# A change to a kernel

A Trainium2 kernel in Tile for eight cores. Each change is traced through the code before it is run; then its result is given, and at the end why.

## The inputs

From the reference program:

~~~python
D_MODEL = 1024
BATCH = 1
SEQ = 2048
DEPTH = 2
GRID_W = 64
CTX_LEN = 256
N_MIXERS = 2
BLK = 128
WINDOW = 128
ROPE_BASE = 10000.0
EPS = 1e-6
NEG_INF = -1e30
A_HEADS = 16
A_KV_HEADS = 4
A_GROUP = A_HEADS // A_KV_HEADS
A_HEAD_DIM = 64
A_WIDTH = A_HEADS * A_HEAD_DIM
A_KV_WIDTH = A_KV_HEADS * A_HEAD_DIM
A_IN = A_WIDTH + 2 * A_KV_WIDTH + A_WIDTH
B_HEADS = 16
B_NOPE = 64
B_ROPE = 32
B_V = 64
B_Q_RANK = 256
B_KV_RANK = 128
B_WIDTH = B_HEADS * B_V
B_IN = B_Q_RANK + B_KV_RANK + B_ROPE + B_WIDTH
kernel_name = "hybrid_swa_sink_mla_dit_prefix"
_drawn_inputs = setup_float32
def setup_float32(seed: int = 0) -> dict:
    key = jax.random.key(0)
    ks = jax.random.split(key, 24)
    f = jnp.float32
    D = D_MODEL
    def w(k, shape, fan_in):
        return jax.random.normal(k, shape, f) * fan_in ** -0.5
    def gain(k, n):
        return 1.0 + 0.02 * jax.random.normal(k, (n,), f)
    return {
        "x": jax.random.normal(ks[0], (BATCH, SEQ, D), f),
        "c": jax.random.normal(ks[1], (BATCH, D), f),
        "ctx": jax.random.normal(ks[2], (BATCH, CTX_LEN, D), f),
        "c_ctx": jax.random.normal(ks[3], (D,), f),
        "norm_g_0": gain(ks[4], D),
        "ada_w_0": w(ks[5], (D, 3 * D), D),
        "ada_b_0": 0.02 * jax.random.normal(ks[6], (3 * D,), f),
        "a_w_in_0": w(ks[7], (D, A_IN), D),
        "a_sinks_0": 0.5 * jax.random.normal(ks[8], (A_HEADS,), f),
        "a_w_o_0": w(ks[9], (A_WIDTH, D), A_WIDTH),
        "norm_g_1": gain(ks[10], D),
        "ada_w_1": w(ks[11], (D, 3 * D), D),
        "ada_b_1": 0.02 * jax.random.normal(ks[12], (3 * D,), f),
        "b_w_in_1": w(ks[13], (D, B_IN), D),
        "b_q_norm_1": gain(ks[14], B_Q_RANK),
        "b_w_uq_1": w(ks[15], (B_Q_RANK, B_HEADS * (B_NOPE + B_ROPE)), B_Q_RANK),
        "b_kv_norm_1": gain(ks[16], B_KV_RANK),
        "b_w_ukv_1": w(ks[17], (B_KV_RANK, B_HEADS * (B_NOPE + B_V)), B_KV_RANK),
        "b_w_o_1": w(ks[18], (B_WIDTH, D), B_WIDTH),
        "final_g": gain(ks[19], D),
    }
def setup_float32(seed=0):
    import zlib
    import numpy as np
    out = dict(_drawn_inputs(seed))
    spreads = {}
    factors = {'norm_g_0': 8.0,
     'ada_b_0': 3.583,
     'a_sinks_0': 8.0,
     'norm_g_1': 8.0,
     'ada_b_1': 4.819,
     'b_q_norm_1': 8.0,
     'b_kv_norm_1': 8.0,
     'final_g': 2.824}
    for name, (base, spread) in spreads.items():
        noise = np.random.default_rng([zlib.crc32(name.encode()), seed]).standard_normal(out[name].shape)
        drawn = base * np.exp(spread * noise) if base else spread * noise
        out[name] = __import__('jax').numpy.asarray(drawn.astype(out[name].dtype))
    for name, factor in factors.items():
        out[name] = (out[name] * factor).astype(out[name].dtype)
    return out
def setup_inputs():
    return {k: jnp.asarray(v).astype(jnp.bfloat16) for k, v in setup_float32(0).items()}
~~~

## The kernel

This version passes the check below. Parts that the changes do not touch are left out, as marked.

~~~python
import numpy as np
import ml_dtypes
import concourse.bass as bass
import concourse.tile as tile
from concourse import mybir
F16 = mybir.dt.float16
BF = mybir.dt.bfloat16
F32 = mybir.dt.float32
ACTF = mybir.ActivationFunctionType
ALU = mybir.AluOpType
AX = mybir.AxisListType
GROUPS = [list(range(8))]
# ... lines 13 to 25 left out
def _angles(rot_dim):
# ... lines 27 to 31 left out
    return np.concatenate([ar, ar, ac, ac], axis=-1)
def _tables():
# ... lines 34 to 66 left out
    tab_q = np.concatenate([cb.T, sb.T], axis=0)
    return dict(tab_a=tab_a, mask=mask.astype(bf), tab_k=tab_k, tab_q=tab_q.astype(np.float16))
def kernel(tc, ins, outs):
    nc = tc.nc
    V, A, G, T, S = nc.vector, nc.scalar, nc.gpsimd, nc.tensor, nc.sync
# ... lines 72 to 75 left out
    PSUM = bass.MemoryType.PSUM
    with (
        tc.tile_pool(name="k", bufs=1) as kp,
        tc.tile_pool(name="w", bufs=2) as wp,
        tc.tile_pool(name="ps", bufs=1, space=PSUM) as pp,
        tc.tile_pool(name="dr", bufs=1, space=bass.MemoryType.DRAM) as dp,
    ):
        A.preload_act_table_set("natural_log_exp_and_others")
        BANKS = dict(bk=6, po=1, fl=1)
        def acc(dt=F32, n=512, tag="bk"):
            return pp.tile([128, n], dt, tag=tag, name=tag, bufs=BANKS[tag])
# ... lines 87 to 89 left out
        S.dma_start(out=vec[0:8, :], in_=rows(ins["c"][0, :]))
# ... lines 91 to 93 left out
        S.dma_start(out=adaw[0][:], in_=ins["ada_w_0"][:, :].rearrange("(k p) c -> p k c", p=128))
# ... lines 95 to 108 left out
        G.memset(id32[:], 1.0)
        G.affine_select(out=id32[:], in_=id32[:], pattern=[[-1, 128]], compare_op=ALU.is_equal, fill=0.0, base=0, channel_multiplier=1)
        idbf = kp.tile([128, 128], BF, name="idbf")
        G.tensor_copy(idbf[:], id32[:])
        id16 = kp.tile([128, 128], F16, name="id16")
        G.tensor_copy(id16[:], id32[:])
        pair = kp.tile([128, 128], F32, name="pair")
        G.tensor_copy(pair[:, 0:64], id32[:, 0:64])
        G.tensor_tensor(out=pair[:, 0:64], in0=pair[:, 0:64], in1=id32[:, 64:128], op=ALU.add)
        G.tensor_copy(pair[:, 64:128], pair[:, 0:64])
        ehot = kp.tile([128, 128], F16, name="ehot")
        G.memset(ehot[:], 0.0)
        G.memset(ehot[0:1, :], 1.0)
        G.memset(ehot[64:65, :], 1.0)
# ... lines 123 to 130 left out
        def vec_part(i):
            c0, n = ((0, 11), (11, 14))[i]
            vps2 = acc(BF, 1024, "po")
            T.transpose(vps2[:, 0:n], vec2[i][:], idbf[0:n, 0:n])
            V.tensor_copy(vecT[:, c0:c0 + n], vps2[:, 0:n])
        ada = kp.tile([128, 2, 2, 24], F32, name="ada")
        modA = kp.tile([128, 2, 2, 8], F32, name="modA")
        am = [kp.tile([128, 3, 2], F32, name=f"am{l}") for l in range(2)]
        def ada_mm(l):
            ps_ = acc(tag="fl")
            for t in range(3):
                for k in range(8):
                    T.matmul(ps_[:, t * 4:t * 4 + 4], lhsT=adaw[l][:, k, t * 128:(t + 1) * 128],
                             rhs=scT[:, k].rearrange("p a b -> p (a b)"), start=k == 0, stop=k == 7)
            p4 = ps_[:, 0:12].rearrange("p (t a b) -> p t a b", a=2, b=2)
            V.tensor_tensor(out=am[l][:], in0=p4[:, :, 0, :],
                            in1=vecT[:, ro[f"ada_b_{l}"]:ro[f"ada_b_{l}"] + 3].unsqueeze(2).to_broadcast([128, 3, 2]), op=ALU.add)
            V.tensor_tensor(out=am[l][:], in0=p4[:, :, 1, :], in1=am[l][:], op=ALU.add)
        def ada_ex(l):
            aG = kp.tile([128, 8, 6], F32, name=f"aG{l}")
            with tc.collective(replica_groups=GROUPS, shared_outs=[aG[:]], sems=1) as cc:
                inc = cc.remote_dma_broadcast_einops(aG[:], am[l][:].rearrange("p a b -> p (a b)"), remote_sem=cc.sems[0],
                                                     repeat="R p f -> S p R f")
                cc.wait_inc(cc.sems[0], inc, acquire=[aG[:]])
            V.tensor_copy(ada[:, l].rearrange("p c (s t) -> p s t c", t=3), aG[:].rearrange("p s (t c) -> p s t c", t=3))
            gT = vecT[:, ro[f"norm_g_{l}"]:ro[f"norm_g_{l}"] + 8].unsqueeze(1).to_broadcast([128, 2, 8])
            V.scalar_tensor_tensor(modA[:, l], ada[:, l, :, 8:16], 1.0, gT, ALU.add, ALU.mult)
        with tc.manual_schedule(engines={mybir.EngineType.Activation, mybir.EngineType.DVE}):
            vps = acc(BF, 1024, "po")
            T.transpose(vps[:, 0:16], vec[:], idbf[0:16, 0:16])
# ... lines 161 to 171 left out
            vec_part(0)
            ada_mm(0)
# ... lines 174 to 185 left out
        ada_ex(0)
        win = ins["a_w_in_0"][:, :].rearrange("(k p) c -> p k c", p=128)
        for hf in range(4):
            S.dma_start(out=wkv[:, hf * 2:hf * 2 + 2, :], in_=win[:, hf * 2:hf * 2 + 2, 1024:1536])
        wq = wp.tile([128, 8, 1024], BF, tag="wbig", name="wq", bufs=3)
        V.tensor_copy(wq[:, 0, 0:1], modA[:, 0, 0, 0:1])
        V.tensor_copy(wq[:, 0, 512:513], modA[:, 0, 0, 0:1])
        for hf in range(2):
# ... lines 194 to 209 left out
        V.tensor_tensor(out=uc[:], in0=pyc[:, 0:256].rearrange("p (k c) -> p k c", k=8),
                        in1=modA[:, 0, 1, :].unsqueeze(2).to_broadcast([128, 8, 32]), op=ALU.mult)
        G.tensor_tensor(out=uc[:], in0=uc[:], in1=ada[:, 0, 1, 0:8].unsqueeze(2).to_broadcast([128, 8, 32]), op=ALU.add)
        G.tensor_copy(hi[:, :, 256:288], uc[:])
        G.tensor_tensor(out=lo[:, :, 256:288], in0=uc[:], in1=hi[:, :, 256:288], op=ALU.subtract)
        for kk in range(4):
# ... lines 216 to 222 left out
            for d in range(2):
                k = 2 * kk + d
                u_ = wp.tile([128, 256], F32, tag="sile", name="u", bufs=3)
                y_ = py_[:, d * 256:d * 256 + 256]
                if d == 0:
                    V.tensor_scalar(u_[:], y_, modA[:, 0, 0, k:k + 1], ada[:, 0, 0, k:k + 1], ALU.mult, ALU.add)
                    A.copy(hi[:, k, 0:256], u_[:])
                    G.tensor_tensor(out=lo[:, k, 0:256], in0=u_[:], in1=hi[:, k, 0:256], op=ALU.subtract)
                else:
                    A.activation(u_[:], y_, ACTF.Identity, scale=modA[:, 0, 0, k:k + 1], bias=ada[:, 0, 0, k:k + 1])
# ... lines 233 to 237 left out
        mask1 = kp.tile([128, 2, 640], BF, tag="m1", name="mask1")
        wg = wp.tile([128, 8, 1024], BF, tag="wbig", name="wg", bufs=3)
        for t_ in (taba[:, 0, 0:1], sinkr[:, 0:1], sinkq[:, 0, 0:1], sinkq[:, 0, 1:2], sinkq[:, 1, 0:1], sinkq[:, 1, 1:2],
                   mask1[:, 0, 0:1], wg[:, 0, 0:1], wg[:, 0, 512:513]):
            G.tensor_copy(t_, hi[:, 2, 0:1])
        S.dma_start(out=taba[:], in_=dr["tab_a"][bass.ds(pid, 1), :, :, :].rearrange("o p t c -> (o p) t c"))
        for nm, n in vparts[2:]:
            S.dma_start(out=vec2[1][ro[nm] - 11:ro[nm] - 11 + n, :], in_=rows(ins[nm][:]))
        S.dma_start(out=sinkr[:], in_=ins["a_sinks_0"][:].partition_broadcast(128))
# ... lines 247 to 250 left out
        S.dma_start(out=mask1[:], in_=dr["mask"][bass.ds(pid, 1), :, :, :].rearrange("o p t c -> (o p) t c"))
        for hf in range(2):
            S.dma_start(out=wg[:, :, hf * 512:(hf + 1) * 512], in_=win[:, :, 1536 + hf * 512:2048 + hf * 512])
        sinkb = kp.tile([128, 2, 4, 2], F32, name="sinkb")
        G.tensor_copy(sinkb[:].rearrange("p a i g -> p a g i"), sinkr[:].rearrange("p (a g i) -> p a g i", a=2, g=2))
        sinkqf = kp.tile([128, 2, 2], F32, name="sinkqf")
        G.tensor_copy(sinkqf[:], sinkq[:])
        shuf = [(i + 16) % 32 for i in range(32)]
        H = [slice(0, 64), slice(64, 128)]
# ... lines 260 to 263 left out
        for k in range(8):
            for t in range(2):
                for hl_, src in enumerate((hi, lo)):
                    T.matmul(pk[t][:, 0:288], lhsT=wkv[:, k, t * 128:(t + 1) * 128], rhs=src[:, k, :],
                             start=k == 0 and hl_ == 0, stop=k == 7 and hl_ == 1)
        for k in range(8):
# ... lines 270 to 275 stand in the diff
        def rope(dst_hi, dst_lo, s_, f_):
            t1 = wp.tile([128, 2, 256], F32, tag="t1", name="t1")
            t2 = wp.tile([128, 2, 256], F32, tag="t2", name="t2")
            V.stream_shuffle(t2[:], f_[:], shuf)
            G.tensor_tensor(out=t1[:], in0=f_[:], in1=taba[:, 0, :].unsqueeze(1).to_broadcast([128, 2, 256]), op=ALU.mult)
            V.tensor_tensor(out=t2[:], in0=t2[:], in1=taba[:, 1, :].unsqueeze(1).to_broadcast([128, 2, 256]), op=ALU.mult)
# ... lines 282 to 287 left out
        for t in range(2):
            A.copy(kf[:, t, :], pk[t][:, 0:256])
            A.copy(ks[:, t, 256:288], pk[t][:, 256:288])
        vown = kp.tile([128, 2, 256], F16, name="vown")
        rope(KN[:, :, 0, :], KN[:, :, 1, :], ks, kf)
        A.copy(vown[:], pv_[:].rearrange("p (b c) -> p b c", b=2))
# ... lines 294 to 300 stand in the diff
        with tc.collective(replica_groups=GROUPS, shared_outs=[KG[:], vcd[:], kxd[:], vxd[:]], sems=2) as cc:
            e0, e1 = cc.sems
            n0 = cc.remote_dma_broadcast_einops(vcd[:], vc[:], remote_sem=e0, repeat="R p f -> S R p f")
            n0 += cc.remote_dma_broadcast_einops(KG[:], KC[:].rearrange("p a h c -> p (a h c)"), remote_sem=e0, repeat="R p f -> S p R f")
            n1 = cc.remote_dma_broadcast_einops(kxd[:], KN[:].rearrange("p a h c -> p (a h c)"), remote_sem=e1, repeat="R p f -> S R p f")
            n1 += cc.remote_dma_broadcast_einops(vxd[:], vown[:].rearrange("p b c -> p (b c)"), remote_sem=e1, repeat="R p f -> S R p f")
            cc.wait_inc(e0, n0, acquire=[KG[:], vcd[:]])
            cc.wait_inc(e1, n1, acquire=[kxd[:], vxd[:]])
        KX = kp.tile([128, 4, 256], F16, name="KX")
        V.tensor_copy(KX[:].rearrange("p a (s c) -> p a s c", s=8), KG[:].rearrange("p s (a c) -> p a s c", a=4))
# ... lines 311 to 317 stand in the diff
                        in_=kxd[bass.ds(nb, 1)].rearrange("o p (a c) -> (o p) a c", a=4)[:, :, o_:o_ + 128])
            S.dma_start(out=vA[:, sd, :, 0:64],
                        in_=vxd[bass.ds(nb, 1)].rearrange("o p (b j d) -> (o p) b j d", b=2, d=64)[:, 1 - sd])
        QN = kp.tile([128, 8, 2, 288], F16, tag="QN", name="QN")
        QC = kp.tile([128, 2, 2, 128], F16, name="QC")
        def heads(t):
# ... lines 324 to 328 left out
        def pass1c(t):
            mc_ = wp.tile([128, 2, 2], F32, tag="mxc", name="mxc", bufs=3)
            st_["mxc", t] = mc_
            st_["mx", t] = wp.tile([128, 2, 2], F32, tag="mx", name="mx", bufs=3)
            s1 = [acc(), acc()]
            for qb in range(2):
                for hf in range(2):
                    T.matmul(s1[hf][:, qb * 256:qb * 256 + 256], lhsT=QN[H[hf], t, 0, qb * 128:(qb + 1) * 128], rhs=KX[H[hf], t // 4 * 2, :],
                             start=qb == 0, stop=qb == 1, skip_group_check=True)
            for hf in range(2):
                V.reduce_max(out=mc_[:, hf, :], in_=s1[hf][:].rearrange("p (q c) -> p q c", q=2), axis=AX.X)
            V.tensor_tensor(out=mc_[:], in0=mc_[:], in1=sinkb[:, t // 4, t % 4, :].unsqueeze(2).to_broadcast([128, 2, 2]), op=ALU.max)
        def pass1(t, qb):
            mx = st_["mx", t]
            s1 = [acc(), acc()]
            for part in range(2):
                for hf in range(2):
                    q_ = QN[H[hf], t, 0, qb * 128:(qb + 1) * 128]
                    if part == 0:
                        T.matmul(s1[hf][:, 0:256], lhsT=q_, rhs=KN[H[hf], t // 4, 0, 0:256], start=True, stop=False, skip_group_check=True)
                    else:
                        T.matmul(s1[hf][:, 256:384], lhsT=q_, rhs=KH[H[hf], t // 4 * 2, qb * 128:qb * 128 + 128], start=False, stop=True,
                                 skip_group_check=True)
            for hf in range(2):
                junk = wp.tile([128, 640], BF, tag="junk", name="junk")
                V.tensor_tensor_reduce(out=junk[:, 0:384], in0=s1[hf][:, 0:384], in1=mask1[:, qb, 0:384], scale=1.0,
                                       scalar=st_["mxc", t][:, hf, qb:qb + 1], op0=ALU.add, op1=ALU.max,
                                       accum_out=mx[:, hf, qb:qb + 1])
        def fin1(t):
            mx = st_["mx", t]
            nz = nzs[t % 2]
            nzv = nz[:].rearrange("p q (h c) -> p h q c", h=2)[:, :, :, 0]
            V.tensor_scalar(nzv, mx[:], -1.0, None, ALU.mult)
            es = wp.tile([128, 2, 2], F32, tag="es", name="es", bufs=3)
            V.tensor_tensor(out=es[:], in0=nzv, in1=sinkb[:, t // 4, t % 4, :].unsqueeze(2).to_broadcast([128, 2, 2]), op=ALU.add)
            A.activation(es[:], es[:], ACTF.Exp)
            st_["es", t] = es
            pm = acc()
            for qb in range(2):
                T.matmul(pm[:, qb * 128:(qb + 1) * 128], lhsT=nz[:, qb, :], rhs=id16[:], start=True, stop=True)
            MN = wp.tile([128, 256], F16, tag="MN", name="MN")
            A.copy(MN[:], pm[:, 0:256])
            st_["MN", t] = MN
        for tp in range(4):
            qf = wp.tile([128, 2, 256], F32, tag="kf", name="qf")
            s_ = wp.tile([128, 2, 288], F32, tag="ksum", name="qsum")
            for d in range(2):
                pq = acc()
                hs = heads(2 * tp + d)
                for k in range(8):
                    for hl_, src in enumerate((hi, lo)):
                        for hf in range(2):
                            T.matmul(pq[H[hf], 0:288], lhsT=wq[:, k, hs[hf] * 64:hs[hf] * 64 + 64], rhs=src[:, k, :],
# ... lines 382 to 386 left out
            G.tensor_copy(QC[:, tp // 2, :, i0:i0 + 64].rearrange("p h (t c) -> p t h c", t=2), QN[:, 2 * tp:2 * tp + 2, :, 256:288])
        adaw[1] = kp.tile([128, 8, 384], BF, tag="s60", name="adaw1")
        V.tensor_copy(adaw[1][:, 0, 0:1], KH[:, 0, 0:1])
        S.dma_start(out=adaw[1][:], in_=ins["ada_w_1"][:, :].rearrange("(k p) c -> p k c", p=128))
        woa = wp.tile([128, 8, 1024], BF, tag="wbig", name="woa", bufs=3)
        wov = ins["a_w_o_0"][:, :].rearrange("(a g i d) c -> a g d i c", a=2, g=2, i=4)
        V.tensor_copy(woa[:, 0, 0:1], KH[:, 0, 0:1])
        V.tensor_copy(woa[:, 4, 0:1], KH[:, 0, 0:1])
        for a in range(2):
            for hf in range(2):
                S.dma_start(out=woa[H[hf], 4 * a:4 * a + 4, :], in_=wov[a, hf])
# ... lines 398 to 400 left out
        S.dma_start(out=wlat[:], in_=winb[:, :, 0:416])
        wgb = wp.tile([128, 8, 1024], BF, tag="wbig", name="wgb", bufs=3)
        for hf in range(2):
            S.dma_start(out=wgb[:, :, hf * 512:(hf + 1) * 512], in_=winb[:, :, 416 + hf * 512:928 + hf * 512])
        silT = kp.tile([128, 8, 288], F16, tag="silT", name="silT")
        def silu_tile(dst, src, shape, add=None):
            e_ = wp.tile([128] + shape, F32, tag="sile", name="sile", bufs=3)
# ... lines 408 to 416 left out
            (G if add is None else V).tensor_tensor(out=dst, in0=x_[:] if add is None else x_, in1=e_[:], op=ALU.mult)
        def gate_a(t):
            pg = acc(tag="fl")
            hs = heads(t)
            for k in range(8):
                for hf in range(2):
                    T.matmul(pg[H[hf], 0:288], lhsT=wg[:, k, hs[hf] * 64:hs[hf] * 64 + 64], rhs=hi[:, k, :], start=k == 0, stop=k == 7)
            silu_tile(silT[:, t, :], pg[:, 0:288], [288])
# ... lines 425 to 429 left out
        def late_loads():
            V.tensor_copy(tabk[:, 0, 0, 0:1], adaw[1][:, 0, 0:1])
            S.dma_start(out=tabk[:], in_=dr["tab_k"][bass.ds(pid, 1)].rearrange("o p i t c -> (o p) i t c"))
            V.tensor_copy(tabq[64:128, 0:1], am[1][64:128, 0, 0:1])
            S.dma_start(out=tabq[64:128, :], in_=dr["tab_q"][:, :])
            V.tensor_copy(wuq[:, :, 0, 0:1], am[1][:, 0, 0:1].unsqueeze(1).to_broadcast([128, 2, 1]))
            uq = ins["b_w_uq_1"][:, :].rearrange("(k p) (h c) -> p k h c", p=128, h=2)
            for k in range(2):
                S.dma_start(out=wuq[:, k, :, 0:96], in_=uq[:, k])
            V.tensor_copy(wukv[:, 0, 0:1], am[1][:, 0, 0:1])
            S.dma_start(out=wukv[:], in_=ins["b_w_ukv_1"][:, :].rearrange("p (h c) -> p h c", h=2))
            V.tensor_copy(fgb[:, 0:1], am[1][:, 0, 0:1])
            for h in range(2):
                S.dma_start(out=fgb[h * 64:(h + 1) * 64, :],
                            in_=ins["final_g"][h * 512:(h + 1) * 512].partition_broadcast(64))
        xT = kp.tile([128, 8, 288], BF, tag="s46", name="xT")
# ... lines 446 to 453 stand in the diff
        ogT = kp.tile([128, 8, 288], F16, tag="s45", name="ogT")
        parts = [[("d", 0, 0, 256), ("d", 128, 0, 256)], [("c", 0, 0, 256), ("c", 128, 0, 256)],
                 [("h", 0, 0, 128), ("h", 128, 128, 128)]]
        def ktile(kind, t, hf, hl_, k0):
            a = t // 4
            if kind == "d":
                return KN[H[hf], a, hl_, k0:k0 + 128]
            return (KX if kind == "c" else KH)[H[hf], a * 2 + hl_, k0:k0 + 128]
        def pass2(t, pi):
            MN = st_["MN", t]
            s2 = [acc(), acc()]
            c0 = 0
            for kind, k0, q0, w in parts[pi]:
                for st in range(4):
                    for hf in range(2):
                        o_ = s2[hf][:, c0:c0 + w]
                        kk = lambda hl_: ktile(kind, t, hf, hl_, k0)
                        l_ = [kk(0), kk(0), kk(1), ehot[H[hf], :]][st]
                        r_ = [QN[H[hf], t, 0, q0:q0 + w], QN[H[hf], t, 1, q0:q0 + w], QN[H[hf], t, 0, q0:q0 + w], MN[H[hf], q0:q0 + w]][st]
                        T.matmul(o_, lhsT=l_, rhs=r_, start=st == 0 and c0 == 0, stop=st == 3 and pi == 1, skip_group_check=True)
                c0 += w
            st_["s2", t, pi] = s2
        def exps(t, pi):
            s2 = st_["s2", t, pi]
# ... lines 478 to 486 stand in the diff
            st_["pe", t, pi] = pe
        def pv_a(t):
            pes = [st_["pe", t, pi] for pi in range(3)]
            es = st_["es", t]
            po = acc(tag="po")
            for hf in range(2):
                for qb in range(2):
                    u = hf * 2 + qb
                    blocks = [(1, qb * 128, 4), (1, 256 + qb * 128, 5), (0, qb * 128, 2), (0, 256 + qb * 128, 3), (2, qb * 128, qb)]
                    for bi, (pi, c_, kb) in enumerate(blocks):
                        T.matmul(po[:, u * 65:(u + 1) * 65], lhsT=pes[pi][:, hf, c_:c_ + 128], rhs=vA[:, kb, t // 4 * 2 + hf, :],
                                 start=u == 0 and bi == 0, stop=u == 3 and bi == 4, skip_group_check=True)
            po4 = po[:, 0:260].rearrange("p (u d) -> p u d", d=65)
            den = wp.tile([128, 4], F32, tag="den", name="den")
            V.tensor_tensor(out=den[:].unsqueeze(2), in0=po4[:, :, 64:65], in1=es[:].rearrange("p h q -> p (h q)").unsqueeze(2), op=ALU.add)
            V.tensor_scalar(den[:], den[:], 16.0, None, ALU.mult)
            V.reciprocal(den[:], den[:])
            on = wp.tile([128, 2, 2, 64], F16, tag="on", name="on")
            V.tensor_tensor(out=on[:].rearrange("p q h d -> p h q d"), in0=po4[:, :, 0:64].rearrange("p (h q) d -> p h q d", q=2),
                            in1=den[:].rearrange("p (h q) -> p h q", q=2).unsqueeze(3).to_broadcast([128, 2, 2, 64]), op=ALU.mult)
            st_["on", t] = on
        def tr_a(t):
            on = st_["on", t]
            pt = acc(F16, 1024)
# ... lines 511 to 517 stand in the diff
                T.matmul(s1[hf][:, 0:256], lhsT=QC[H[hf], a, 0, :], rhs=KX[H[hf], a * 2, :], start=True, stop=True)
            for hf in range(2):
                V.reduce_max(out=mc[:, hf:hf + 1], in_=s1[hf][:, 0:256], axis=AX.X)
            V.tensor_tensor(out=mc[:], in0=mc[:], in1=sinkqf[:, a, :], op=ALU.max)
            nmc = wp.tile([128, 128], F16, tag="nmc", name="nmc")
            V.memset(nmc[:], 0.0)
            nv = nmc[:].rearrange("p (h c) -> p h c", h=2)[:, :, 0]
            V.tensor_scalar(nv, mc[:], -1.0, None, ALU.mult)
# ... lines 526 to 535 stand in the diff
                    for hf in range(2):
                        kk = lambda hl_: KX[H[hf], a * 2 + hl_, 128 * b:128 * b + 128]
# ... lines 538 to 546 stand in the diff
                    T.matmul(po[:, hf * 65:hf * 65 + 65], lhsT=pe[:, hf, b * 128:b * 128 + 128], rhs=vA[:, 4 + b, a * 2 + hf, :],
                             start=hf == 0 and b == 0, stop=hf == 1 and b == 1, skip_group_check=True)
            po4 = po[:, 0:130].rearrange("p (u d) -> p u d", d=65)
            dc = wp.tile([128, 2], F32, tag="dc", name="dc")
            V.tensor_tensor(out=dc[:].unsqueeze(2), in0=po4[:, :, 64:65], in1=ec[:].unsqueeze(2), op=ALU.add)
            V.tensor_scalar(dc[:], dc[:], 16.0, None, ALU.mult)
# ... lines 553 to 558 stand in the diff
                            in1=silT[:, 4 * a:4 * a + 4, 256:288], op=ALU.mult)
        gb = kp.tile([128, 1024], BF, tag="xc", name="gb")
        def make_gb():
            for half in range(2):
                pg = acc(tag="fl")
                for k in range(4):
                    n = half * 4 + k
                    gk = wp.tile([128, 1], F16, tag="gk", name="gk")
                    V.tensor_copy(gk[:], ada[:, 1, 0, 16 + n:17 + n])
                    T.matmul(pg[:, k * 128:(k + 1) * 128], lhsT=gk[:].to_broadcast([128, 128]), rhs=id16[:], start=True, stop=True)
                A.copy(gb[:, half * 512:(half + 1) * 512], pg[:, 0:512])
        sh16 = kp.tile([128, 2, 8], F16, name="sh16")
        shW = [kp.tile([128, 416], F32, name=f"shW{i}") for i in range(2)]
        def shift_lat(c):
            c0, n = (0, 128) if c == 0 else (256, 32)
            ps_ = acc(tag="fl")
            for k in range(8):
                T.matmul(ps_[:n, c0:416], lhsT=sh16[:, c, k:k + 1].to_broadcast([128, n]), rhs=wlat[:, k, c0:416], start=k == 0, stop=k == 7)
            A.copy(shW[c][:n, c0:416], ps_[:n, c0:416])
        shg = kp.tile([128, 8], F32, name="shg")
        def shift_gate():
            ps_ = acc(tag="fl")
            for t in range(8):
                for k in range(8):
                    T.matmul(ps_[:, t:t + 1], lhsT=wgb[:, k, t * 128:(t + 1) * 128], rhs=sh16[:, 0, k:k + 1], start=k == 0, stop=k == 7)
            V.tensor_copy(shg[:], ps_[:, 0:8])
        pass1c(0)
        gate_a(0)
        pass1(0, 0)
# ... lines 588 to 636 stand in the diff
        def scale_wob(k):
            G.tensor_tensor(out=wob[:, k, :], in0=wob[:, k, :], in1=gb[:], op=ALU.mult)
        gate16 = kp.tile([128, 2, 8], F32, name="gate16")
        V.tensor_scalar(gate16[:], ada[:, 0, :, 16:24], 16.0, None, ALU.mult)
        x1T = kp.tile([128, 8, 288], F32, tag="hlat", name="x1T")
        x1b = kp.tile([128, 8, 256], BF, tag="xall", name="x1b")
        x1m = kp.tile([128, 8, 288], F16, tag="lo", name="x1m")
        sq = kp.tile([128, 8, 288], BF, name="sq")
        for n in range(8):
# ... lines 646 to 653 left out
            G.tensor_copy(x1b[:, n, :], x1T[:, n, 0:256])
        ntk = [(128, 0), (128, 0), (32, 256)]
        ms = kp.tile([128, 3], F32, name="ms")
        V.memset(ms[:], 1.0)
        rn = kp.tile([128, 3], F32, name="rn")
        latf = kp.tile([128, 3, 416], F32, name="latf")
        ss2 = kp.tile([128, 3, 2], F32, name="ss2")
# ... lines 661 to 668 stand in the diff
            pl = acc()
            for k in range(8):
                T.matmul(pl[:n, c0:416], lhsT=x1m[:, k, i * 128:i * 128 + n], rhs=wlat[:, k, c0:416], start=k == 0, stop=k == 7)
            plat[i] = pl
        latents(2)
        pms = acc()
# ... lines 675 to 689 left out
        for i in (2, 0, 1):
# ... lines 691 to 698 left out
            if i < 2:
                r1 = wp.tile([128, 32], F32, tag="r1", name="r1")
                r2 = wp.tile([128, 32], F32, tag="r2", name="r2")
                G.tensor_tensor(out=r1[:], in0=latf[:, i, 384:416], in1=tabk[:, i, 0, :], op=ALU.mult)
# ... lines 703 to 705 left out
                for b in range(2):
                    G.tensor_tensor(out=r24[:, :, b, :], in0=src4[:, :, 1 - b, :], in1=tb4[:, :, b, :], op=ALU.mult)
                G.tensor_tensor(out=lat[:, i, 384:416], in0=r1[:], in1=r2[:], op=ALU.add)
            else:
                G.tensor_copy(lat[:n, i, 384:416], latf[:n, i, 384:416])
# ... lines 711 to 713 left out
            T.transpose(pkc[:, i * 128:i * 128 + n], lat[:n, i, 256:384], id16[:n, :n])
            T.transpose(pkr[64:96, i * 128:i * 128 + n], lat[:n, i, 384:416], id16[:n, :n])
            if i < 2:
                for k in range(2):
                    T.transpose(pcq[:, k * 256 + i * 128:k * 256 + i * 128 + 128], lat[:, i, k * 128:(k + 1) * 128], id16[:])
        mq = mine[:, 288:800].rearrange("p (c k t) -> p k c t", c=4, k=2)
# ... lines 720 to 722 left out
        V.tensor_scalar(mine[:, 0:288], pkc[:, 0:288], vecT[:, ro["b_kv_norm_1"]:ro["b_kv_norm_1"] + 1], None, ALU.mult)
        A.copy(minr[64:96, :], pkr[64:96, 0:288])
# ... lines 725 to 730 left out
        with tc.collective(replica_groups=GROUPS, shared_outs=[kvG[:], cqG0, cqG1, kBt[64:96, 0], kBt[64:96, 1]], sems=4) as cc:
            def send(dst, src, sm):
                return cc.remote_dma_broadcast_einops(dst, src, remote_sem=sm, repeat="R p f -> S p R f")
            i3 = send(cqG0, mine[:, 288:416], cc.sems[3])
            i0 = send(kvG[:], mine[:, 0:288], cc.sems[0])
            i1 = sum(send(kB[h][64:96], minr[64:96, :], cc.sems[1]) for h in range(2))
            i2 = send(cqG1, mine[:, 416:800], cc.sems[2])
# ... lines 738 to 754 left out
        for k in range(2):
            for a in range(2):
                G.tensor_scalar(wuq[:, k, :, 96 + a * 16:104 + a * 16], wuq[:, k, :, 72 + a * 16:80 + a * 16], -1.0, None, ALU.mult)
                G.tensor_copy(wuq[:, k, :, 104 + a * 16:112 + a * 16], wuq[:, k, :, 64 + a * 16:72 + a * 16])
# ... lines 759 to 762 left out
        for h in range(2):
            G.memset(kf[h][96:97, :], 1.0)
# ... lines 765 to 776 left out
        def make_q(c, h, tag="bk", eng=G):
            q_ = wp.tile([128, 512], F16, tag="qB", name="qB", bufs=4)
# ... lines 779 to 795 left out
            for b in range(nb):
                T.matmul(pv[:, b * 128:(b + 1) * 128], lhsT=kvf[:, (g * 4 + b) * 128:(g * 4 + b + 1) * 128], rhs=wukv[:, :, 64:128],
                         start=True, stop=True)
            A.copy(vB[:, g * 4:g * 4 + nb, :, 0:64], pv[:, 0:nb * 128].rearrange("p (b h d) -> p b h d", h=2, d=64))
        units = [(c, h) for c in range(4) for h in range(2)]
        groups = [list(range(4 * g, min(18, 4 * g + 4))) for g in range(5)]
# ... lines 802 to 807 stand in the diff
            if g == 0:
                mxs[ui, qb] = wp.tile([128, 5], F32, tag="mxB", name="mxB", bufs=3)
            mxt = mxs[ui, qb]
            c0, w = g * 512, 512 if g < 4 else 256
            s1 = acc()
# ... lines 813 to 823 stand in the diff
        def final_send(c):
            oT = wp.tile([128, 512], BF, tag="kf", name="oTB")
            pt = acc(BF, 1024)
            for qb in range(4):
                T.transpose(pt[:, qb * 128:(qb + 1) * 128], fin_state[c][:, qb].rearrange("p h d -> p (h d)"), idbf[:])
            V.tensor_copy(oT[:], pt[:, 0:512])
# ... lines 830 to 836 left out
        def final_x1(c):
            py = acc(tag="fl")
            fch[c] = py
            for hf in range(2):
                for q4 in range(4):
                    T.matmul(py[hf * 64:(hf + 1) * 64, q4 * 128:(q4 + 1) * 128], lhsT=x1b[:, hf * 4 + q4, c * 64:(c + 1) * 64], rhs=idbf[:],
                             start=q4 == 0, stop=False, skip_group_check=True)
# ... lines 844 to 847 left out
        def final_mm(c, k):
            py = fch[c]
            for hf in range(2):
                T.matmul(py[hf * 64:(hf + 1) * 64, :], lhsT=fch["og", c][:, k, :], rhs=wob[:, k, hf * 512:(hf + 1) * 512],
                         start=False, stop=k == 7, skip_group_check=True)
# ... lines 853 to 875 left out
        def finish(ui):
            c, h = units[ui]
            po = pos.pop(ui)
# ... lines 879 to 886 left out
        def step_pv():
            ui, qb, g, pe = pend.pop(0)
            if (qb, g) == (0, 0):
                pos[ui] = acc(tag="po")
            for j, kb in enumerate(groups[g]):
                T.matmul(pos[ui][:, qb * 65:(qb + 1) * 65], lhsT=pe[:, j * 128:(j + 1) * 128], rhs=vB[:, kb, units[ui][1], :],
                         start=kb == 0 and qb == 0, stop=kb == 17 and qb == 3, skip_group_check=True)
            if (qb, g) == (3, 4):
                finish(ui)
        LEAD, FIRST = 11, 7
        done = [FIRST]
        with tc.manual_schedule(engines={mybir.EngineType.PE}):
# ... lines 899 to 901 left out
            for ui, (c, h) in enumerate(units):
                for kb in range(20):
                    qb, g = kb // 5, kb % 5
                    s2 = acc()
                    w = len(groups[g]) * 128
                    for j, k_ in enumerate(groups[g]):
                        T.matmul(s2[:, j * 128:(j + 1) * 128], lhsT=kf[h][0:97, k_ * 128:(k_ + 1) * 128], rhs=qB[c, h][0:97, qb * 128:(qb + 1) * 128],
                                 start=True, stop=True)
                    pe = wp.tile([128, 512], BF, tag="peB", name="peB", bufs=6)
                    A.activation(pe[:, 0:w], s2[:, 0:w], ACTF.Exp)
                    step = ui * 20 + kb
# ... lines 913 to 916 left out
                    if g == 2:
                        nb = ui * 4 + qb + 1
                        if nb < 32:
                            pass1_fin(*blocks[nb])
                    if kb == (1 if h == 0 else 4) and ui + 2 < 8:
                        make_q(*units[ui + 2])
                    if kb < 3 or kb > 4:
                        for _ in range(2 if kb in (5, 6) else 1):
                            if len(pend) >= 3:
                                step_pv()
                    pend.append((ui, qb, g, pe))
                    if ui == 0 and kb in (6, 14):
                        gate_b(6 if kb == 6 else 7, "fl")
                    if ui == 0 and kb % 3 == 0:
                        scale_wob(kb // 3)
                    if ui == 1 and kb == 7:
                        scale_wob(7)
# ... lines 934 to 946 stand in the diff
                        if kb == 2:
                            final_out(c - 1)
            while pend:
                step_pv()
        final_x1(3)
        final_send(3)
        final_og(3)
        for k in range(8):
            final_mm(3, k)
        final_sq(3)
        final_out(3)
~~~

## The check

Each version is built for the chip and then run in the instruction-level simulator with its race detector on. The run must end, and the outputs must be finite and agree with the reference within bounds. A version can fail by a data race, a semaphore race, a deadlock, NaN or inf, wrong values, a read of memory that it has not written, or a refusal by the build. The simulator fills memory that was never written with NaN and refuses most reads of bytes that still belong to an earlier tile. Tile gives a tile its slot at its first write; tiles of one tag take their slots in the order in which the code first writes them, while other ready work may be reordered; a deadlock over slots is found when the kernel is built.

## Change 1, to the kernel above

~~~diff
--- before.py
+++ after.py
@@ -270,6 +270,7 @@
             for b in range(2):
                 T.matmul(pv_[:, b * 256:b * 256 + 256], lhsT=hi[:, k, b * 128:(b + 1) * 128], rhs=wkv[:, k, 256:512],
                          start=k == 0 and b == 0, stop=k == 7 and b == 1, skip_group_check=True)
+        for k in range(8):
             T.matmul(pvc[0:32, 0:256], lhsT=hi[:, k, 256:288], rhs=wkv[:, k, 256:512], start=k == 0, stop=k == 7)
         vc = kp.tile([32, 256], F16, name="vc")
         A.copy(vc[:], pvc[0:32, 0:256])
@@ -294,7 +295,7 @@
         KC = kp.tile([128, 2, 2, 32], F16, name="KC")
         G.tensor_copy(KC[:], KN[:, :, :, 256:288])
         G.tensor_copy(vA[:, 2:4, :, 0:64], vown[:].rearrange("p b (h d) -> p b h d", d=64))
-        KG = kp.tile([128, 8, 128], F16, name="KG")
+        KG = kp.tile([128, 8, 128], F16, tag="s2", name="KG")
         vcd = dp.tile([8, 32, 256], F16, name="vcd")
         kxd = dp.tile([8, 128, 1152], F16, name="kxd")
         vxd = dp.tile([8, 128, 512], F16, name="vxd")
@@ -311,7 +312,7 @@
         vflat = vcd[:].rearrange("s c f -> (s c) f")
         for b in range(2):
             S.dma_start(out=vA[:, 4 + b, :, 0:64], in_=vflat[b * 128:(b + 1) * 128, :].rearrange("p (j d) -> p j d", j=4))
-        KH = kp.tile([128, 4, 256], F16, name="KH")
+        KH = kp.tile([128, 4, 256], F16, tag="s2b", name="KH")
         for sd, nb in enumerate(((pid + 7) % 8, (pid + 1) % 8)):
             o_ = 128 * (1 - sd)
             S.dma_start(out=KH[:, :, sd * 128:(sd + 1) * 128],
@@ -446,8 +447,8 @@
         def make_xT():
             for k0, nk in [(0, 3), (3, 3), (6, 2)]:
                 pt = acc(BF, 1024)
-                for d in range(nk):
-                    for i in range(3):
+                for i in range(3):
+                    for d in range(nk):
                         n = ntok[i]
                         T.transpose(pt[:, d * 288 + colof[i]:d * 288 + colof[i] + n], srcs[i][:, (k0 + d) * 128:(k0 + d + 1) * 128], idbf[:n, :n])
                 V.tensor_copy(xT[:, k0:k0 + nk, :], pt[:, 0:nk * 288].rearrange("p (d c) -> p d c", c=288))
@@ -478,9 +479,11 @@
             w_ = 256 if pi == 2 else 512
             if pi != 1:
                 m0 = 128 if pi == 0 else 0
-                for hf in range(2):
-                    T.matmul(s2[hf][:, m0:m0 + 256], lhsT=idbf[:], rhs=mask1[:, pi // 2, 384:640],
-                             start=False, stop=True, skip_group_check=True)
+                for r in range(2):
+                    for hf in range(2):
+                        rg = H[(hf + r) % 2]
+                        T.matmul(s2[hf][:, m0:m0 + 256], lhsT=idbf[rg, :], rhs=mask1[rg, pi // 2, 384:640],
+                                 start=False, stop=r == 1, skip_group_check=True)
             pe = wp.tile([128, 2, 512], BF, tag="peB", name="pe", bufs=6)
             for hf in range(2):
                 A.activation(pe[:, hf, 0:w_], s2[hf][:, 0:w_], ACTF.Exp)
@@ -511,7 +514,8 @@
             for qb in range(2):
                 T.transpose(pt[:, qb * 128:(qb + 1) * 128], on[:, qb].rearrange("p h d -> p (h d)"), id16[:])
             V.tensor_tensor(out=ogT[:, t, 0:256], in0=pt[:, 0:256], in1=silT[:, t, 0:256], op=ALU.mult)
-        def attn_ctx(a):
+        cst = {}
+        def ctx1(a):
             s1 = [acc(), acc()]
             mc = wp.tile([128, 2], F32, tag="mc", name="mc")
             for hf in range(2):
@@ -526,10 +530,16 @@
             ec = wp.tile([128, 2], F32, tag="ec", name="ec")
             V.tensor_tensor(out=ec[:], in0=nv, in1=sinkqf[:, a, :], op=ALU.add)
             A.activation(ec[:], ec[:], ACTF.Exp)
+            cst["nmc", a], cst["ec", a] = nmc, ec
+        def ctx2(a):
+            nmc = cst["nmc", a]
             pm = acc(tag="fl")
             T.matmul(pm[:, 0:128], lhsT=nmc[:], rhs=id16[:], start=True, stop=True)
             mcz = wp.tile([128, 128], F16, tag="mcz", name="mcz")
             A.copy(mcz[:], pm[:, 0:128])
+            cst["mcz", a] = mcz
+        def ctx3(a):
+            mcz = cst["mcz", a]
             s2 = [acc(), acc()]
             for b in range(2):
                 for st in range(4):
@@ -538,9 +548,12 @@
                         l_ = [kk(0), kk(0), kk(1), ehot[H[hf], :]][st]
                         r_ = [QC[H[hf], a, 0, :], QC[H[hf], a, 1, :], QC[H[hf], a, 0, :], mcz[H[hf], :]][st]
                         T.matmul(s2[hf][:, b * 128:b * 128 + 128], lhsT=l_, rhs=r_, start=st == 0, stop=st == 3)
-            pe = wp.tile([128, 2, 512], BF, tag="peB", name="pe", bufs=6)
+            pe = wp.tile([128, 2, 256], BF, tag="pec", name="pec", bufs=1)
             for hf in range(2):
                 A.activation(pe[:, hf, 0:256], s2[hf][:, 0:256], ACTF.Exp)
+            cst["pe", a] = pe
+        def ctx4(a):
+            pe, ec = cst["pe", a], cst["ec", a]
             po = acc(tag="fl")
             for hf in range(2):
                 for b in range(2):
@@ -553,6 +566,9 @@
             V.reciprocal(dc[:], dc[:])
             onc = wp.tile([128, 2, 64], F16, tag="onc", name="onc")
             V.tensor_tensor(out=onc[:], in0=po4[:, :, 0:64], in1=dc[:].unsqueeze(2).to_broadcast([128, 2, 64]), op=ALU.mult)
+            cst["onc", a] = onc
+        def ctx5(a):
+            onc = cst["onc", a]
             pt = acc(F16, 1024, "fl")
             T.transpose(pt[:, 0:128], onc[:].rearrange("p h d -> p (h d)"), id16[:])
             V.tensor_tensor(out=ogT[:, 4 * a:4 * a + 4, 256:288], in0=pt[:, 0:128].rearrange("p (t c) -> p t c", t=4),
@@ -588,49 +604,54 @@
         pass1(0, 1)
         gate_a(1)
         fin1(0)
-        for t in range(9):
-            if t < 7:
-                pass1c(t + 1)
-            if t < 8:
-                pass2(t, 1)
-                exps(t, 1)
-            if t < 7:
-                pass1(t + 1, 0)
-            if t < 8:
-                pass2(t, 0)
-                exps(t, 0)
-            if t > 0:
-                pv_a(t - 1)
-            if t < 7:
-                pass1(t + 1, 1)
-            if t < 8:
-                pass2(t, 2)
-                exps(t, 2)
-            if t > 0:
-                tr_a(t - 1)
-            if t < 7:
-                fin1(t + 1)
-            if t < 6:
-                gate_a(t + 2)
-            if t == 0:
-                vec_part(1)
-                ada_mm(1)
-                late_loads()
-                ada_ex(1)
-                V.tensor_copy(sh16[:], ada[:, 1, :, 0:8])
-            if t == 1:
-                make_xT()
-            if t == 2:
-                attn_ctx(0)
-            if t == 3:
-                shift_lat(0)
-            if t == 4:
-                shift_lat(1)
-                make_gb()
-            if t == 5:
-                attn_ctx(1)
-            if t == 6:
-                shift_gate()
+        with tc.manual_schedule(engines={mybir.EngineType.PE}):
+            for t in range(10):
+                if t < 7:
+                    pass1c(t + 1)
+                    pass1(t + 1, 0)
+                if t < 8:
+                    pass2(t, 1)
+                    exps(t, 1)
+                    pass2(t, 0)
+                    exps(t, 0)
+                if t < 7:
+                    pass1(t + 1, 1)
+                if t < 8:
+                    pass2(t, 2)
+                    exps(t, 2)
+                if t in (2, 5):
+                    ctx1(t // 3)
+                if t in (3, 6):
+                    ctx3(t // 3 - 1)
+                if t < 6:
+                    gate_a(t + 2)
+                if 0 < t < 9:
+                    pv_a(t - 1)
+                if t > 1:
+                    tr_a(t - 2)
+                if t in (2, 5):
+                    ctx2(t // 3)
+                if t in (3, 6):
+                    ctx4(t // 3 - 1)
+                if t in (4, 7):
+                    ctx5(t // 3 - 1)
+                if t < 7:
+                    fin1(t + 1)
+                if t == 1:
+                    vec_part(1)
+                    ada_mm(1)
+                    late_loads()
+                    ada_ex(1)
+                    V.tensor_copy(sh16[:], ada[:, 1, :, 0:8])
+                if t == 2:
+                    make_xT()
+                if t == 4:
+                    shift_lat(0)
+                    shift_lat(1)
+                if t == 5:
+                    make_gb()
+                if t == 6:
+                    shift_gate()
         wob = wp.tile([128, 8, 1024], BF, tag="wbig", name="wob", bufs=3)
         for hf in range(2):
             S.dma_start(out=wob[:, 4 * hf:4 * hf + 4, :], in_=ins["b_w_o_1"][512 * hf:512 * hf + 512, :].rearrange("(k p) c -> p k c", p=128))
@@ -661,8 +682,8 @@
         V.memset(ss2[:], 1.0)
         rl = kp.tile([128, 3, 2], F32, name="rl")
         lat = kp.tile([128, 3, 416], F16, tag="s60", name="lat")
-        mine = kp.tile([128, 800], F16, name="mine")
-        minr = kp.tile([128, 288], F16, name="minr")
+        mine = kp.tile([128, 800], F16, tag="s2", name="mine")
+        minr = kp.tile([128, 288], F16, tag="s2b", name="minr")
         plat = {}
         def latents(i):
             n, c0 = ntk[i]
@@ -802,6 +823,9 @@
         blocks = [(ui, qb) for ui in range(8) for qb in range(4)]
         pieces = [(blk, g) for blk in blocks for g in range(5)]
         mxs, nms = {}, {}
+        nmz = [kp.tile([128, 128], F16, name=f"nmz{i}") for i in range(3)]
+        for z in nmz:
+            G.memset(z[:], 0.0)
         def pass1_piece(i):
             (ui, qb), g = pieces[i]
             c, h = units[ui]
@@ -813,11 +837,11 @@
             T.matmul(s1[:, 0:w], lhsT=qB[c, h][0:96, qb * 128:(qb + 1) * 128], rhs=kf[h][0:96, c0:c0 + w], start=True, stop=True)
             V.reduce_max(out=mxt[:, g:g + 1], in_=s1[:, 0:w], axis=AX.X)
             if g == 4:
-                nms[ui, qb] = wp.tile([128, 1], F16, tag="nmB", name="nmB", bufs=3)
-                V.tensor_reduce(out=nms[ui, qb][:], in_=mxt[:], axis=AX.X, op=ALU.max, negate=True)
+                nms[ui, qb] = nmz[(ui * 4 + qb) % 3]
+                V.tensor_reduce(out=nms[ui, qb][:, 96:97], in_=mxt[:], axis=AX.X, op=ALU.max, negate=True)
         def pass1_fin(ui, qb):
             pm = acc()
-            T.matmul(pm[96:97, 0:128], lhsT=nms[ui, qb][:], rhs=id16[:], start=True, stop=True)
+            T.matmul(pm[:, 0:128], lhsT=nms[ui, qb][:], rhs=id16[:], start=True, stop=True)
             A.copy(qB[units[ui]][96:97, qb * 128:(qb + 1) * 128], pm[96:97, 0:128])
         fin_state = {}
         oAs = {}
@@ -934,13 +958,12 @@
                     if h == 0 and ui > 0:
                         if kb == 5:
                             final_send(c - 1)
-                        if kb == 13:
-                            final_x1(c - 1)
                         if kb == 14:
                             final_og(c - 1)
-                        if kb > 15:
-                            final_mm(c - 1, 2 * (kb - 16))
-                            final_mm(c - 1, 2 * (kb - 16) + 1)
+                        if kb == 17:
+                            final_x1(c - 1)
+                            for k in range(8):
+                                final_mm(c - 1, k)
                     if h == 1 and ui > 1:
                         if kb == 0:
                             final_sq(c - 1)
~~~

### Trace

1. Diff, hunk by hunk.
   - V projection: the `pvc` matmuls leave the `pv_` loop for a `for k in range(8)` loop of their own.
   - `KG` and `mine` share tag `s2`; `KH` and `minr` share tag `s2b` (pool `kp`, bufs=1).
   - `make_xT`: the loops over `i` and `d` swap.
   - `exps`: each K=128 mask matmul becomes two K=64 matmuls on `idbf[rg, :]` and `mask1[rg, ...]`, into the same `s2[hf]`.
   - `attn_ctx` is cut into `ctx1` to `ctx5`; its `pe` moves from `peB` to `pec` (bufs=1).
   - The main loop runs to `t` = 9 under a manual PE schedule, with `tr_a` one trip later and the layer-1 work moved.
   - `nmB` [128,1] is replaced by three zeroed `nmz` [128,128]; `pm` is written on 128 partitions.
   - `final_x1` moves to `kb == 17`, followed by all eight `final_mm`.

2. `pvc`. Are all eight products still summed? `start=k == 0, stop=k == 7` remains, over `hi[:, k, 256:288]` and `wkv[:, k, 256:512]`. The output tile is unchanged and `A.copy(vc[:], pvc[0:32, 0:256])` follows. The sum is the same.

3. Tags. `KG` is 8*128*2 = 2048 B, `mine` 1600 B. Could `mine` overwrite a `KG` still in use? `KG` is filled remotely, `cc.wait_inc(e0, n0, acquire=[KG[:], vcd[:]])` takes the full count, and the printed reader is the copy into `KX`. `mine` is first written after the latents of layer 1, and its slot waits for that reader. `KH` (2048 B) is read last in `pass2(7,2)` and `minr` is written at `A.copy(minr[64:96, :], ...)`; the send reads only `minr[64:96, :]`, which that copy fills. Whether the left-out lines use `s2` or `s2b` is not shown. Space: `nmz` adds 768 B and `pec` 2048 B at most, while sharing saves 2176 B; growth is small.

4. `make_xT`. Every (d, i) pair still lands at `d * 288 + colof[i]`. The PSUM page says that a 2-byte transpose never accumulates, so the order of transposes that only overwrite disjoint columns changes no value. Closed.

5. Loop indices. `ctx1` runs at t=2 (a=0) and t=5 (a=1); `ctx3` at t=3 (3//3-1=0) and t=6 (1); `ctx5` at t=4 (0) and t=7 (1). Is `silT` ready for `ctx5`? For a=0 it needs tiles 0 to 3, and `gate_a(5)` is issued at t=3; for a=1 it needs 4 to 7, and `gate_a(7)` is issued at t=5. `cst` names are each stored before being read. `pec` has one slot: `ctx4(0)` at t=3 reads it before `ctx3(1)` at t=6 writes it.

6. Slots in the loop. `peB`, 6 slots: at trip t three `pe` tiles of t are written while those of t-1 live, 6 in all, then `pv_a(t - 1)` frees three. At t=0 only three exist; at t=8 `pv_a(7)` reads the last. `on`, pool default 2: `on(t-1)` is written at trip t, and `tr_a(t - 2)` follows, so two live at once and the older is freed before trip t+1. `bk`, 6 slots: `pass1c` 2, `pass1(t+1,0)` 2, `pass2(t,1)` 2 gives 6; `pass2(t,0)` waits for `reduce_max` of `pass1c`, whose matmuls are already ahead on PE. `pass1(t+1,1)` waits for the `tensor_tensor_reduce` of part 0, and `pass2(t,2)` for the exponentials of part 1. `fl` and `po` have one bank, and each user's readers depend only on PE work ahead of them. No cycle appears. `tr_a` runs t=2..9, covering 0..7.

7. Moved layer-1 work. `ada_ex(1)` and `sh16` are at t=1; `shift_lat` at t=4, `make_gb` at t=5 and `shift_gate` at t=6 all read later. `vec_part(1)` takes `po` after `pv_a(0)`. The dependencies are in code order.

8. `nmz`. Does the wide matmul put the value on row 96? `nms[...][:, 96:97]` holds the negated maxima and the other 127 columns are zero from `G.memset`, so `nms.T @ id16` has row 96 as the transposed column and `A.copy` reads `pm[96:97]`. Reuse: block m's piece g=4 is index 5m+4, issued about 11 steps early, near step 5m-7; `pass1_fin` of m-3 is at step 5(m-4)+2 = 5m-18, earlier on PE. The DVE write can wait for it without a cycle.

9. Final part. For ui=2 (c=1), `final_send(0)` at kb 5, `final_og(0)` at 14, then `final_x1(0)` and k = 0..7 at 17; `final_sq(0)` comes at ui=3, kb 0. `wob` scaling ended at ui=1, kb 7. Each k is added once.

10. `exps` mask, arithmetic. `idbf[0:64].T @ mask1[0:64]` plus the other half gives the identity times the mask, each half once per `s2[hf]`. Columns `m0:m0+256` were already written by `pass2`, so both add. Values are right if the writes are separate.

11. `exps` mask, row tiles. Which array rows write which bank? With `rg = H[(hf + r) % 2]`, the issue order is:
   - r=0, hf=0: partitions 0-63 into `s2[0]`;
   - r=0, hf=1: partitions 64-127 into `s2[1]`;
   - r=1, hf=0: partitions 64-127 into `s2[0]`;
   - r=1, hf=1: partitions 0-63 into `s2[1]`.
   So bank `s2[0]` is written first from row tile 0 and then from row tile 64, at the same 256 columns and all four quadrants. `s2[1]` gets the same in reverse.

12. Is there an order between those two? In `pass2`, `ktile` and `QN[H[hf], ...]` keep each `s2[hf]` on one row tile; the removed mask matmul used all 128 rows and so shared rows with every neighbour. The new halves share no rows. No read by another engine stands between them: `A.activation` comes only after r=1, so no semaphore wait falls in the gap. The only order is PE queue order. The Trainium skill (PSUM) states that different row tiles may not access one PSUM bank at the same time, that software must synchronise them, and that two such TensorE writes into one bank and quadrant raise `PSUM_COLLISION`, at four or more fp32 columns; here there are 256.

13. Could completion order close it? The Trainium skill (TensorE) says that matmuls start and end in program order, but also that matmuls on distinct row groups run concurrently, about 4 ns apart. The intervening `s2[1]` matmul occupies rows 64-127 and delays the third one, so the real overlap may be only the draining tail. That is a matter of timing, not of a wait; nothing in the code makes the third matmul start after the first one's last write. The exposure stands at every t from 0 to 7 for pi=0 and pi=2.

14. Weighing. Slots, indices, tags and the `nmz` rewrite close. The one place left open is step 11: two row tiles accumulate into one bank with only queue order between them, on every trip, first at t=0 in `exps(0, 0)`. A pass remains possible if the staggering is counted as separation. The forecast is a PSUM bank conflict between TensorE writes, in the class of data races.

Verdict before the run: it fails with a data race (chance of passing: 33 in 100).

### Result

The version failed with a data race.

~~~text
concourse.bass_interp.WorkerRaceCondition: Worker process crashed during simulation: 1 (exit code 1), 2 (exit code 1), 3 (exit code 1), 4 (exit code 1), 5 (exit code 1), 6 (exit code 1), 7 (exit code 1), 8 (exit code 1)
Worker 1 raised bass_rust.PsumBankConflict: PSUM bank conflict (core 0): PE WRITE(bk_949) and the earlier PE WRITE(bk_949) both use PSUM bank 2, partitions 0-31, and nothing orders them: the earlier instruction is PE instruction #946 and engine PE is only synchronized with PE instructions through #872. PSUM collision: two Tensor Engine matmuls from different row tiles (stationary operands at SBUF partitions 0 and 64, tiling mode 64x128) write the same PSUM bank quadrant (partitions 0-127 and 0-127) without ordering. The PE array runs different row tiles of one tiling mode concurrently; on trn2 [cut]
Prior Instruction I-967 :  PE Matmult wait:S[DMAHW7_88]>=48 out=[dt.float32@bk_949_set+128:[[512, 128], [1, 256]]] in=[dt.bfloat16@mask1_325_set+384:[[1280, 64], [1, 256]], dt.bfloat16@idbf_124_set:[[128, 64], [1, 128]]] start_tensor_calc=False stop_tensor_calc=False tile_size=(64, 128) tile_position=(0, 0) ldweights=False  layer=timed_kernel
Current Instruction I-969 :  PE Matmult out=[dt.float32@bk_949_set+128:[[512, 128], [1, 256]]] in=[dt.bfloat16@mask1_325_set+82304:[[1280, 64], [1, 256]], dt.bfloat16@idbf_124_set+8192:[[128, 64], [1, 128]]] start_tensor_calc=False stop_tensor_calc=True tile_size=(64, 128) tile_position=(64, 0) ldweights=False  update:S[PE_88]+=19 layer=timed_kernel
Prior Instruction Traceback:
File "kernel.py", line 616, in kernel
exps(t, 0)
File "kernel.py", line 485, in exps
T.matmul(s2[hf][:, m0:m0 + 256], lhsT=idbf[rg, :], rhs=mask1[rg, pi // 2, 384:640],
~~~

## Trying a fix

Steps 11 and 12 found this fault: prior I-967 reads rows 0-63, current I-969 reads rows 64-127 (82304 = 64*1280 + 384), both into bk_949 from column 128, s2[0] of exps(t, 0). One full-row mask matmul per bank supplies the missing order; a halved sum cannot.

~~~diff
--- before.py
+++ after.py
@@ -480,9 +480,7 @@
             if pi != 1:
                 m0 = 128 if pi == 0 else 0
-                for r in range(2):
-                    for hf in range(2):
-                        rg = H[(hf + r) % 2]
-                        T.matmul(s2[hf][:, m0:m0 + 256], lhsT=idbf[rg, :], rhs=mask1[rg, pi // 2, 384:640],
-                                 start=False, stop=r == 1, skip_group_check=True)
+                for hf in range(2):
+                    T.matmul(s2[hf][:, m0:m0 + 256], lhsT=idbf[:], rhs=mask1[:, pi // 2, 384:640],
+                             start=False, stop=True, skip_group_check=True)
             pe = wp.tile([128, 2, 512], BF, tag="peB", name="pe", bufs=6)
             for hf in range(2):
~~~

Each s2 bank now gets its pass2 products from one row tile and then one mask matmul on all 128 rows, the pairing that the passing kernel used. No tile, slot or byte is added, and the mask sum is unchanged. The other printed accumulations keep to one row tile per bank. The risk left is a second fault later in the run, in the shared s2 and s2b tags, the nmz columns or a left-out line; the build itself went through. Chance of passing: 86 in 100.

The patched version passed the check.

The run confirms that with one mask matmul per bank the program ends with values in bounds and no second fault behind the first; the patched version was not run on a chip. The patch cures the fault by removing the racing pair, adds no wait, and gives up the split into two K=64 matmuls, with the rest of the change kept. "a halved sum cannot" is too strong: two halves would also do with a real order between them. "Each s2 bank now gets" a mask matmul is too wide: `exps` adds none for pi=1. No other printed place needs mending.

## Why change 1 failed

The deciding rule is in the Trainium skill's PSUM page and in the message: different row tiles of one tiling mode may not write one bank and quadrant at the same time, and software must order them.

Before the change, `lhsT=idbf[:]` with `rhs=mask1[:, pi // 2, 384:640]` was one matmul over all 128 rows, so no second row tile added the mask to the bank.

A chip is exposed too: the page reports error 1004 for such writes at four or more fp32 columns. Whether these two would overlap there was not run.

The trace in hindsight. The forecast before the first run was right. Steps 11 and 12 decided it: they give the issue order, the shared columns and the missing wait. Step 13's doubt, whether staggering behind the `s2[1]` matmul counts as separation, is settled for the check: it does not.

One number is loose, and the growth drawn from it is not there. Step 3 puts `pec` at 2048 B at most and calls the growth small; its one slot of 2*256 BF elements is 1024 B, so by the step's other sums the space shrinks by 384 B. One step is loosely worded. Step 6 says "`fl` and `po` have one bank, and each user's readers depend only on PE work ahead of them." The reader of the `fl` tile of `ctx4` also needs Activation's `ec`, and the reader of the `po` tile of `pv_a` needs `es`. The step's point stands, since the PE work that those values need is issued ahead. Step 14 says "on every trip"; trips 8 and 9 run no `exps`, so the exposure is at t from 0 to 7, as step 13 has it.

Step 3 left open whether left-out lines use `s2` or `s2b`. The patched version keeps both shared tags and passed, so whatever those lines hold, the sharing causes no failure in the check.

To carry over. When a matmul is split along its contraction rows, check that halves on different row tiles do not write the same PSUM bank and quadrant with only PE queue order between them, even when the sum is right.
